# A change to a kernel

A Trainium2 kernel in raw Bass. Each change is traced through the code before it is run; then its result is given, and at the end why.

## The inputs

From the reference program:

~~~python
D_MODEL = 1024
BATCH = 1
SEQ = 1024
DEPTH = 2
GRID_W = 64
CTX_LEN = 256
HEAD_DIM = 64
ROPE_THETA = 10000.0
EPS = 1e-6
Q_BLOCK = 128
NEG_INF = -1e30
ATTN_SCALE = HEAD_DIM ** -0.5
A_HEADS = 8
A_KV_HEADS = 2
B_HEADS = 8
B_KV_HEADS = 2
B_WINDOW = 128
C_WIDTH = 512
C_CONV = 31
D_HEADS = 8
NA_KH = 8
NA_KW = 16
A_Q = A_HEADS * HEAD_DIM
A_KV = A_KV_HEADS * HEAD_DIM
B_Q = B_HEADS * HEAD_DIM
B_KV = B_KV_HEADS * HEAD_DIM
D_W = D_HEADS * HEAD_DIM
EVEN_WIDTHS = (A_Q, A_KV, A_KV, A_Q, B_Q, B_KV, B_KV, B_Q)
ODD_WIDTHS = (C_WIDTH, C_WIDTH, C_WIDTH, D_W, D_W, D_W, D_W)
EVEN_IN = sum(EVEN_WIDTHS)
ODD_IN = sum(ODD_WIDTHS)
EVEN_MIX = A_Q + B_Q
ODD_MIX = C_WIDTH + D_W
DEPTH_2 = 1
CHUNK = 64
N_MIXERS = 4
GLA_HEADS = 4
GLA_DK = (D_MODEL // 2) // GLA_HEADS
GLA_DV = D_MODEL // GLA_HEADS
GLA_GATE_RANK = 16
GLA_TAU = 16.0
GLA_IN = 2 * GLA_HEADS * GLA_DK + 2 * GLA_HEADS * GLA_DV + GLA_GATE_RANK
POOL_WINDOWS = (2, 4, 8, 16)
POOL_GROUPS = len(POOL_WINDOWS)
def setup_inputs(seed=0):
    out = dict(first_inputs(seed))
    for name, value in second_inputs(seed + 1).items():
        if name != "x":
            out[name + "_2"] = value
    return out
def setup_inputs(seed=0):
    import zlib
    import numpy as np
    out = dict(_drawn_inputs(seed))
    spreads = {}
    factors = {'mod_b': 3.976,
     'norm_g': 5.072,
     'a_q_gain': 8.0,
     'a_k_gain': 8.0,
     'b_sink': 8.0,
     'c_dw_b': 8.0,
     'c_ln_g': 7.54,
     'c_ln_b': 8.0,
     'd_rpb': 8.0,
     'ffn_norm_w_2': 4.266,
     'final_norm_w_2': 2.838,
     'gla_norm_w_2': 4.95,
     'ffn_conv_b_2': 4.321}
    for name, (base, spread) in spreads.items():
        noise = np.random.default_rng([zlib.crc32(name.encode()), seed]).standard_normal(out[name].shape)
        drawn = base * np.exp(spread * noise) if base else spread * noise
        out[name] = __import__('jax').numpy.asarray(drawn.astype(out[name].dtype))
    for name, factor in factors.items():
        out[name] = (out[name] * factor).astype(out[name].dtype)
    return out
~~~

## The kernel

This version passes the check below. Parts that the changes do not touch are left out, as marked.

~~~python
from contextlib import ExitStack
import concourse.bass as bass
from concourse import mybir
from concourse.alu_op_type import AluOpType as ALU
ACT = mybir.ActivationFunctionType
F32 = mybir.dt.float32
AX_X = mybir.AxisListType.X
P = 128
LAT, CTX, D = 1024, 256, 1024
TOK = LAT + CTX
KT = D // P
BANK = 512
SLOT = 3 * BANK
HEADS, DH, QT = 8, 64, LAT // P
EPS = 1e-6
WSLOTS = 4
UP_T, DOWN_K = 44, 22
GH, GDV, CHUNK, NCH = 4, 256, 64, LAT // 64
CONV = 31
PAD = CONV // 2
GRID = 64
# ... lines 22 to 28 stand in the diff
    GBASE[_n] = NW
    NW += _c
VEC = [("c", 16), ("mod_b", 48), ("norm_g", 16), ("q_gain", 1), ("k_gain", 1), ("sink", 8), ("conv_w", 4 * CONV),
       ("conv_b", 4), ("ln_g", 4), ("ln_b", 4), ("final_g", 8), ("mix_g", 8), ("ffn_g", 8), ("out_g", 8),
       ("gate_b", 4), ("gla_g", 8), ("ffn_w", 3 * UP_T), ("ffn_b", UP_T)]
VOFF, NV = {}, 0
for _n, _c in VEC:
    VOFF[_n] = NV
    NV += _c
RPB_ROWS, RPB_PAD = 20, 64
# ... lines 39 to 45 stand in the diff
            if ph == "evA" and m >= 1:
                out.append((ph, "ssq", m - 1))
        out += [(ph, "v", i) for i in range(TOK // P)]
        if ph == "evA":
            out.append((ph, "ssq", 4))
        out += [(ph, "gate", m) for m in range(4)]
    out += [("evO", "res", m) for m in range(KT)]
    out += [("n1", "nrm", 0)]
    for j in range(4):
        out += [("od", "cgl", j), ("od", "cv", j)]
    out += [("od", "v", i) for i in range(TOK // P)]
    out += [("od", "cg", j) for j in range(4)]
# ... lines 58 to 75 left out
TILES = product_tiles()
TINDEX = {key: t for t, key in enumerate(TILES)}
# ... lines 78 to 98 left out
def program(nc, wall, wdown, wglr, wgate2, vec, xl_in, xc_in, consts, ropes, bmask, dmask, rpb, out):
    with ExitStack() as ctx:
        def sb(name, shape):
            return ctx.enter_context(nc.sbuf_tensor(name, shape, F32))
        def sem(name):
            return ctx.enter_context(nc.semaphore(name))
        XL = sb("x_lat", [P, KT, LAT])
        XC = sb("x_ctx", [P, KT * CTX])
        XCv = XC[:, :].rearrange("p (k n) -> p k n", k=KT)
        CST = sb("consts", [P, 3 * P])
        IDENT, ONES, BONES = CST[:, 0:P], CST[:, P:2 * P], CST[:, 2 * P:3 * P]
        V = sb("vectors", [P, NV])
        SC = sb("silu_c", [P, KT, 2])
        MOD = sb("modulation", [P, 2, 24, 2])
        MA = sb("mod_scale", [P, 2, KT, 2])
        GQ = sb("q_gain_scaled", [P, 1])
# ... lines 115 to 117 left out
        MODRAW = sb("modulation_raw", [P, 24, 2])
        ARENA = 41760
        A = sb("arena", [P, ARENA])
        expanded = nc.dram_tensor("expanded_bias", (HEADS, RPB_ROWS, GRID, GRID), F32, kind="Internal").ap()
        ps = ctx.enter_context(nc.psum_tensor("ps", [P, 8 * BANK], F32))
        def area(off, *shape):
            n = 1
            for x in shape:
                n *= x
            assert off + n <= ARENA, (off, n)
            v = A[:, off:off + n]
            if len(shape) == 2:
                v = v.rearrange("p (a b) -> p a b", a=shape[0])
            return v
        def vcol(name, i=0, n=1):
            return V[:, VOFF[name] + i:VOFF[name] + i + n]
        W = area(0, WSLOTS, KT * P).rearrange("p s (k m) -> p s k m", k=KT)
# ... lines 135 to 138 left out
        ROPE = area(32256, 2, LAT)
        SCR = 34304
        SQ = area(SCR, 2, TOK)
        RS = area(SCR + 2 * TOK, TOK)
# ... lines 143 to 149 left out
        BT = area(4096, 2, HEADS * D_LOCAL)
# ... lines 151 to 156 left out
        SMASK = area(37888, LAT)
        S01 = area(38912, 2, LAT)
        STATE = area(40960, 2, GDV)
        ACTV = area(12288, DOWN_K, LAT)
        FACC = area(34816, 4, LAT)
        WD = [area(38912, DOWN_K, P), area(0, DOWN_K, P)]
        SG = area(36984, LAT)
        ZERO = area(41080, CTX)
        GSMALL_2 = XC[0:16, 0:512]
        GSMALL_W = XC[:, 512:512 + KT * 16]
        GSMALL_Wv = GSMALL_W.rearrange("p (k m) -> p k m", k=KT)
        def NSQ(ph, k):
            return {"n0": SQ, "n1": SQ, "n2": area(14336, 2, LAT), "n3": area(14336, 2, LAT),
                    "n4": area(12288, 2, LAT), "n5": area(4096, 2, LAT)}[ph][:, k % 2, :]
        def NRS(ph):
            return {"n0": RS, "n1": RS, "n2": area(18552, LAT), "n3": area(18552, LAT), "n4": area(14336, LAT),
                    "n5": area(6144, LAT)}[ph]
        def up_ffn(m):
            return m // 2 + (m % 2) * DOWN_K
        w_in = [sem(f"weights_in_slot{i}") for i in range(WSLOTS)]
        w_mod = sem("mod_weights_used")
        ps_ready = sem("product_ready")
        ps_free = [sem(f"product_slot{i}_free") for i in range(2)]
# ... lines 180 to 186 stand in the diff
        bmask_in = sem("band_mask_in")
        dmask_in = [sem(f"grid_mask_in{i}") for i in range(2)]
        bias_in = [sem(f"bias_rows_in{i}") for i in range(2)]
        bias_ready = sem("bias_ready")
# ... lines 191 to 198 stand in the diff
        x_done = sem("residual_written")
        sq_ready = sem("squares_ready")
        sq_used = sem("squares_summed")
# ... lines 202 to 237 left out
        def tile(ph, kind, i=0):
            t = TINDEX[(ph, kind, i)]
            return t, slot(t)
        NORM_CTX = ("n0", "n1")
# ... lines 242 to 244 left out
        SQU_BASE, b = {}, 0
# ... lines 246 to 248 left out
        SQ_BASE, HN_BASE, H_BASE = {}, {}, {}
# ... lines 250 to 316 left out
        for name, units in att_units.items():
            width = {"A": TOK, "B": 640, "D": D_LOCAL + CTX}[name]
            base = SCR if name != "D" else 14336
            at = {"units": units, "plan": attention_plan(units, HEADS),
                  "P": area(base, 2, width), "PT": area(base + 2 * width, 2, width),
                  "ON": area(base + 4 * width, BANK),
                  "gate": (lambda a, b: G[:, 0:4, a:b]) if name == "A" else
# ... lines 324 to 326 left out
            at["tb"] = [6 * BANK] if name == "A" else [6 * BANK, 2 * BANK]
            at["t_free"] = [sem(f"att{name}_t_free{i}") for i in range(len(at["tb"]))]
            for s in ("scores", "maxed", "exped", "t_ready", "pv", "normed", "sink_in", "sink_out", "mixed"):
# ... lines 330 to 335 stand in the diff
            nb = len(at["tb"])
            return at["t_free"][tg % nb], tg // nb + 1
        def tgs(at, u):
            return [x for st in at["plan"] for x in st["T"] if x[1] == u]
        def weights_done(g):
            ph = next(n for n, c in STREAM if GBASE[n] <= g < GBASE[n] + c)
            i = g - GBASE[ph]
# ... lines 343 to 349 stand in the diff
                key = ((ph, "cgl" if i % 2 == 0 else "cv", i // 2) if i < 8 else (ph, "v", TOK // P - 1) if i < 12 else
                       (ph, ("cg", "dq", "dk", "dg")[(i - 12) // 4], i % 4))
            elif ph == "gla":
# ... lines 353 to 356 left out
            else:
                key = (ph, "res", i)
            return ps_ready, TINDEX[key] + 1
        block = ctx.enter_context(nc.Block())
# ... lines 361 to 378 stand in the diff
                load_weight(g)
            for m in range(KT):
                if m == 0:
                    sp.wait_ge(gm_ready, 8)
                    sp.wait_ge(ps_ready, TINDEX[("glaO", "res", 0)] + 1)
                if m == 1:
                    sp.wait_ge(ps_ready, TINDEX[("up", "up", UP_T - 1)] + 1)
                if m >= 2:
                    sp.wait_ge(ps_ready, TINDEX[("down", "res", m - 2)] + 1)
                sp.dma_start(WD[m % 2], wdown[m].rearrange("p (k m) -> p k m", k=DOWN_K)).then_inc(down_in[m % 2], 16)
            for k in range(KT):
                sp.wait_ge(h_ready, H_READY_OUT + k + 1)
                sp.dma_start(out[:, k, :], XL[:, k, :]).then_inc(outs, 16)
# ... lines 392 to 397 stand in the diff
            for n in range(2):
                pool.wait_ge(qk_done, 5 * (n + 1))
                pool.tensor_copy(KZ[1][64:128, :], KZ[0][64:128, :]).then_inc(pool_done, 1)
# ... lines 401 to 403 left out
                pool.nop().then_inc(keys_ready, 1)
# ... lines 405 to 407 left out
            def bias(cls):
                s = cls % 2
                qt = D_CLASS.index(cls)
                if cls == 0:
                    pool.wait_ge(table_in, 16)
                    pool.wait_ge(ps_ready, TINDEX[("od", "dg", 3)] + 1)
                    pool.wait_ge(mix_ready, 4)
                if cls >= 2:
                    last = max(i for i in range(QT) if D_CLASS[i] == cls - 2)
                    pool.wait_ge(att["D"]["maxed"], (last + 1) * HEADS)
                for half in range(2):
                    e = D_BASE[qt] - 2 * qt - half + 7 + 2
                    for h in range(HEADS):
                        dst = BT[64 * half:64 * half + 64, s, h * D_LOCAL:(h + 1) * D_LOCAL].rearrange("p (r c) -> p r c", r=10)
                        src = expanded[h, e:e + 10].rearrange("r q k -> q r k")
                        pool.dma_start(dst, src).then_inc(bias_in[s], 16)
# ... lines 424 to 426 left out
                for h in range(HEADS):
                    dst = BT[:, s, h * D_LOCAL:(h + 1) * D_LOCAL]
                    pool.tensor_tensor(dst, dst, XC[:, s * D_LOCAL:(s + 1) * D_LOCAL], ALU.add).then_inc(bias_ready, 1)
# ... lines 430 to 435 left out
            pool.wait_ge(ps_ready, TINDEX[("odO", "res", KT - 1)] + 1)
# ... lines 437 to 443 left out
        def _(pe):
            def wait_slot(t):
                if t >= 2:
                    pe.wait_ge(ps_free[t % 2], t // 2)
            def wait_weight(g):
                pe.wait_ge(w_in[g % WSLOTS], 16 * (g // WSLOTS + 1))
            def product(key, g, rhs, chunks, k_ready=None):
                t, o = tile(*key)
                wait_weight(g)
                wait_slot(t)
                for k in range(KT):
                    if k_ready:
                        pe.wait_ge(*k_ready(k))
                    for c, n in chunks:
                        mm = pe.matmul(ps[:, o + c:o + c + n], W[:, g % WSLOTS, k, :], rhs(k, c, n),
                                       start=(k == 0), stop=(k == KT - 1))
                mm.then_inc(ps_ready, 1)
            full = ((0, 512), (512, 512), (LAT, CTX))
            lat = ((0, 512), (512, 512))
            def hrow(k, c, n):
                return H[:, k, c:c + n]
# ... lines 465 to 494 stand in the diff
                    t, o = tile(ph, "ssq", m)
                    wait_slot(t)
                    pe.wait_ge(sq_ready, SQ_BASE["evA"] + m + 1)
                    for c, n in full:
                        mm = pe.matmul(ps[:, o + c:o + c + n], BONES, SQ[:, m % 2, c:c + n], start=True, stop=True)
                    mm.then_inc(ps_ready, 1)
                for m in range(5):
                    product((ph, "qk", m), g0 + m, hrow, full, (lambda k: (h_ready, k + 1)) if first and m == 0 else None)
                    if first and m >= 1:
                        ssq(m - 1)
                wait_weight(g0 + 5)
                for i in range(TOK // P):
                    t, o = tile(ph, "v", i)
                    wait_slot(t)
                    for k in range(KT):
                        mm = pe.matmul(ps[:, o:o + P], H[:, k, i * P:(i + 1) * P], W[:, (g0 + 5) % WSLOTS, k, :],
                                       start=(k == 0), stop=(k == KT - 1))
                    mm.then_inc(ps_ready, 1)
# ... lines 513 to 519 stand in the diff
                for s in range(2):
                    pe.wait_ge(ps_free[s], (t_next + 1 - s) // 2)
                for st in at["plan"]:
                    def scores(i):
# ... lines 524 to 526 left out
                        if i == 0 and name == "D":
# ... lines 528 to 583 left out
            attention("A", TINDEX[("evB", "qk", 0)])
            pe.wait_ge(att["A"]["exped"], len(att["A"]["units"]))
            pe.wait_ge(att["A"]["mixed"], 10)
            even_half("evB", False)
            pe.wait_ge(qk_done, 10)
            pe.wait_ge(keys_ready, 2)
            pe.wait_ge(v_ready, 20)
            attention("B", TINDEX[("evO", "res", 0)])
# ... lines 592 to 606 stand in the diff
                for x, kind in enumerate(("cgl", "cv")):
                    first = j == 0 and x == 0
                    product(("od", kind, j), g0 + 2 * j + x, hrow, lat, (lambda k: (h_ready, 8 + k + 1)) if first else None)
            for i in range(4):
                wait_weight(g0 + 8 + i)
            for i in range(TOK // P):
                t, o = tile("od", "v", i)
                wait_slot(t)
                for k in range(KT):
                    mm = pe.matmul(ps[:, o:o + 512], H[:, k, i * P:(i + 1) * P], W[:, :, k, :],
                                   start=(k == 0), stop=(k == KT - 1))
                mm.then_inc(ps_ready, 1)
# ... lines 619 to 621 left out
            t, o = tile("od", "lnm")
# ... lines 623 to 627 left out
            mm.then_inc(ps_ready, 1)
            t, o = tile("od", "lnv")
            wait_slot(t)
            for j in range(4):
                pe.wait_ge(sq_ready, SQ_BASE["ln"] + j + 1)
                for c, n in lat:
                    mm = pe.matmul(ps[:, o + c:o + c + n], ONES, XC[:, c:c + n], start=(j == 0), stop=(j == 3))
                if j < 3:
                    mm.then_inc(sq_used, 1)
            mm.then_inc(ps_ready, 1)
            pe.wait_ge(g_ready, G_BASE["od_end"])
            attention("D", TINDEX[("odO", "res", 0)])
            pe.wait_ge(att["D"]["mixed"], QT)
# ... lines 641 to 648 left out
            g0 = GBASE["gla"]
# ... lines 650 to 657 left out
            mm.then_inc(ps_ready, 1)
            pe.wait_ge(glr_ready, 1)
            for m in range(4):
# ... lines 661 to 664 left out
                mm.then_inc(ps_ready, 1)
                if m % 2 == 0:
                    for i in range(4):
                        wait_weight(g0 + 4 + 2 * m + i)
                for n in range(4 * m, 4 * m + 4):
# ... lines 670 to 675 left out
                    mm.then_inc(ps_ready, 1)
# ... lines 677 to 688 left out
            for s in range(2):
                pe.wait_ge(ps_free[s], (tn + 1 - s) // 2)
# ... lines 691 to 717 left out
            for h in range(GH):
                t, o = tile("glaN", "ssq", h)
                wait_slot(t)
                for j in range(2):
                    pe.wait_ge(sq_ready, SQ_BASE["glaN"] + 2 * h + j + 1)
                    for c, n in lat:
                        mm = pe.matmul(ps[:, o + c:o + c + n], ONES, S01[:, 0, c:c + n], start=(j == 0), stop=(j == 1))
                    if j == 0:
                        mm.then_inc(sq_used, 1)
                mm.then_inc(ps_ready, 1)
# ... lines 728 to 733 left out
            for m in range(KT):
                t, o = tile("down", "res", m)
# ... lines 736 to 743 left out
                mm.then_inc(ps_ready, 1)
            norm_sums("n5")
        @block.scalar
        def _(act):
            count = [0]
            def link(ins):
                count[0] += 1
                ins.then_inc(act_done, 1)
                act.wait_ge(act_done, count[0])
            def ready(ph, kind, i=0):
                t, o = tile(ph, kind, i)
                act.wait_ge(ps_ready, t + 1)
                return t, o
            used = [0]
            def squares(ph):
                for k in range(KT):
                    if ph in X_BASE:
# ... lines 761 to 771 stand in the diff
            def modulate(layer, base):
                for k in range(KT):
                    act.wait_ge(hn, base + k + 1)
                    act.activation(H[:, k, LAT:TOK], H[:, k, LAT:TOK], ACT.Identity, bias=MOD[:, layer, k, 1:2],
# ... lines 776 to 782 stand in the diff
            act.wait_ge(mod_ready, 1)
            modulate(0, 0)
            def even_half(ph, first):
                for m in range(5):
                    t, o = ready(ph, "qk", m)
                    if first:
                        if m >= 2:
                            act.wait_ge(ps_ready, TINDEX[(ph, "ssq", m - 2)] + 1)
                        act.activation(QK[:, m, :], ps[:, o:o + TOK], ACT.Copy)
                        act.activation(SQ[:, m % 2, :], ps[:, o:o + TOK], ACT.Square).then_inc(sq_ready, 1)
                        act.wait_ge(sq_ready, SQ_BASE["evA"] + m + 1)
                        act.nop().then_inc(ps_free[t % 2], 1)
                        if m >= 1:
                            root("evA", m - 1, RS)
                    else:
                        act.activation(QK[:, m, :], ps[:, o:o + TOK], ACT.Copy,
                                       scale=scale_q if m < 4 else 1.0).then_inc(ps_free[t % 2], 1)
                        act.wait_ge(ps_free[t % 2], t // 2 + 1)
                        act.nop().then_inc(raw_ready, 1)
                if first:
                    root("evA", 4, RS)
                for m in range(4):
                    t, o = ready(ph, "gate", m)
                    act.activation(G[:, (0 if first else 4) + m, :], ps[:, o:o + TOK], ACT.Silu).then_inc(ps_free[t % 2], 1)
            def attention(name):
# ... lines 808 to 817 left out
                for n_st, st in enumerate(at["plan"]):
                    if name == "D" and n_st + 3 < len(units):
                        pad_queries(n_st + 3)
                    if st["X"] is not None:
# ... lines 822 to 828 left out
                        src = at["P"][:, u % 2, 0:c1 - c0] if masked else ps[:, o + c0:o + c1]
# ... lines 830 to 846 left out
            act.wait_ge(mod_ready, 2)
            modulate(1, 8)
            for j in range(4):
# ... lines 850 to 854 left out
                act.nop().then_inc(ps_free[t % 2], 1)
            def evac(key, dst, n, func=ACT.Copy, scale=1.0):
                t, o = ready(*key)
                act.activation(dst, ps[:, o:o + n], func, scale=scale).then_inc(ps_free[t % 2], 1)
                act.wait_ge(ps_free[t % 2], t // 2 + 1)
                act.nop().then_inc(g_ready, 1)
# ... lines 861 to 872 left out
            for j in range(4):
                act.wait_ge(ln_sub, j + 1)
                if j:
                    act.wait_ge(sq_used, SQU_BASE["ln"] + j)
                act.activation(XC[:, 0:LAT], U[:, j, PAD:PAD + LAT], ACT.Square).then_inc(sq_ready, 1)
            root("ln", 0, XC[:, LAT:2 * LAT])
            for j in range(4):
                act.wait_ge(ln_mul, j + 1)
                act.activation(U[:, j, PAD:PAD + LAT], U[:, j, PAD:PAD + LAT], ACT.Silu, bias=vcol("ln_b", j),
                               scale=vcol("ln_g", j)).then_inc(ln_act, 1)
# ... lines 883 to 891 left out
            act.activation(GLR[0:16, :], ps[0:16, o:o + LAT], ACT.Copy).then_inc(ps_free[t % 2], 1)
            act.wait_ge(ps_free[t % 2], t // 2 + 1)
            act.nop().then_inc(glr_ready, 1)
# ... lines 895 to 912 left out
            for h in range(GH):
                act.wait_ge(kt_ready, h + 1)
                act.activation(GKT[:, h, :], ps[:, TB:TB + LAT], ACT.Copy).then_inc(kt_free, 1)
# ... lines 916 to 923 left out
            for h in range(GH):
                for j in range(2):
                    if j:
                        act.wait_ge(sq_used, SQU_BASE["glaN"] + h + 1)
                    elif h:
                        act.wait_ge(ps_ready, TINDEX[("glaN", "ssq", h - 1)] + 1)
                    act.activation(S01[:, 0, :], HG[:, 2 * h + j, :], ACT.Square).then_inc(sq_ready, 1)
# ... lines 931 to 933 left out
            for m in range(UP_T):
# ... lines 935 to 938 left out
                act.activation(FACC[:, m % 4, :], ps[:, o:o + LAT], ACT.Identity, bias=vcol("ffn_b", i),
                               scale=vcol("ffn_w", 3 * i + 2)).then_inc(fa_ready, 1)
# ... lines 941 to 946 left out
        def _(dve):
            count = [0]
            def link(ins):
                count[0] += 1
                ins.then_inc(dve_done, 1)
                dve.wait_ge(dve_done, count[0])
            def ready(ph, kind, i=0):
                t, o = tile(ph, kind, i)
                dve.wait_ge(ps_ready, t + 1)
                return t, o
            def mean_square(name, i, o, t, rs, width, n):
                dve.tensor_scalar(rs, ps[:, o:o + width], 1.0 / n, EPS, ALU.mult, ALU.add).then_inc(ps_free[t % 2], 1)
                dve.wait_ge(ps_free[t % 2], t // 2 + 1)
# ... lines 960 to 970 stand in the diff
                        dve.tensor_tensor(H[:, k, 0:LAT], XL[:, k, :], rs[:, 0:LAT], ALU.mult).then_inc(hn, 1)
                    else:
                        dve.scalar_tensor_tensor(dst(k), XL[:, k, :], vcol(gain, k), rs, ALU.mult, ALU.mult).then_inc(h_ready, 1)
                if full:
# ... lines 975 to 992 stand in the diff
                    dve.wait_ge(qk_done, n_rope[0])
                n_rope[0] += 1
                x = QK[:, m, 0:LAT]
                link(dve.stream_shuffle(SW, x, [i ^ 1 for i in range(32)]))
                link(dve.tensor_tensor(x, x, ROPE[:, 0, :], ALU.mult))
                link(dve.tensor_tensor(SW, SW, ROPE[:, 1, :], ALU.mult))
                dve.tensor_tensor(x, x, SW, ALU.add).then_inc(qk_done, 1)
            def even_half(ph, first):
                if first:
                    dve.wait_ge(rope_in, 16)
                def qknorm(m):
                    t, o = ready(ph, "ssq", m)
                    mean_square("evA", m, o, t, RS, TOK, DH)
                    dve.wait_ge(sq_ready, SQ_BASE["evA"] + m + 1)
                    gain = GQ[:, 0:1] if m < 4 else vcol("k_gain")
                    link(dve.scalar_tensor_tensor(QK[:, m, :], QK[:, m, :], gain, RS, ALU.mult, ALU.mult))
                    rope(m)
                for m in range(5):
                    if first:
# ... lines 1012 to 1016 left out
                for i in range(TOK // P):
                    t, o = ready(ph, "v", i)
                    if not first and i == 0:
                        dve.wait_ge(att["A"]["pv"], 80)
# ... lines 1021 to 1026 stand in the diff
                at = att[name]
                units = at["units"]
                for st in at["plan"]:
                    if st["NORM"] is not None:
# ... lines 1031 to 1034 left out
                        if at["sink"]:
                            dve.wait_ge(at["sink_out"], g + 1)
                            link(dve.tensor_tensor(ST[:, s, 2, :], ST[:, s, 2, :], ST[:, s, 3, :], ALU.add))
# ... lines 1038 to 1047 left out
                    if st["OT"]:
# ... lines 1049 to 1056 left out
                        dve.engine_nop().then_inc(at["mixed"], 1)
                    if st["S"] is not None:
# ... lines 1059 to 1070 left out
                        else:
# ... lines 1072 to 1083 left out
                            else:
                                link(dve.tensor_tensor_reduce(pt, ps[:, o + c0:o + c1], un["mask"], 1.0, -3e38,
                                                              ALU.add, ALU.max, mx))
                        if at["sink"]:
                            dve.scalar_tensor_tensor(nm, mx, -1.0, NSINK[:, h:h + 1], ALU.mult, ALU.min).then_inc(at["maxed"], 1)
                            if h == HEADS - 1:
                                dve.wait_ge(at["maxed"], u + 1)
                                dve.tensor_tensor(ST[:, g % 2, 3, :], ST[:, g % 2, 1, :], vcol("sink", 0, 8), ALU.add)\
                                   .then_inc(at["sink_in"], 1)
            link(dve.tensor_scalar(NSINK[:, :], vcol("sink", 0, 8), -1.0, None, ALU.mult))
            even_half("evA", True)
            attention("A")
# ... lines 1096 to 1102 stand in the diff
                        dve.tensor_tensor(XL[:, m, :], ps[:, o:o + LAT], XL[:, m, :], ALU.add).then_inc(ps_free[t % 2], 1)
                    else:
                        if gated == 0:
                            dve.scalar_tensor_tensor(XCv[:, m, :], ps[:, o + LAT:o + TOK], MOD[:, 0, 16 + m, 1:2], XCv[:, m, :],
                                                     ALU.mult, ALU.add)
                        dve.scalar_tensor_tensor(XL[:, m, :], ps[:, o:o + LAT], MOD[:, gated, 16 + m, 0:1], XL[:, m, :],
# ... lines 1109 to 1121 stand in the diff
                t, o = ready("od", "cv", j)
                dve.wait_ge(sig_ready, j + 1)
                dve.tensor_tensor(U[:, j, PAD:PAD + LAT], ps[:, o:o + LAT], SG, ALU.mult).then_inc(ps_free[t % 2], 1)
                dve.wait_ge(ps_free[t % 2], t // 2 + 1)
                dve.engine_nop().then_inc(u_done, 1)
            for j in range(4):
# ... lines 1128 to 1131 left out
                link(dve.tensor_scalar(acc, U[:, j, 0:LAT], V[:, w:w + 1], vcol("conv_b", j), ALU.mult, ALU.add))
# ... lines 1133 to 1136 left out
            for j in range(4):
                dve.scalar_tensor_tensor(U[:, j, PAD:PAD + LAT], ps[:, o:o + LAT], -1.0 / 512, U[:, j, PAD:PAD + LAT],
                                         ALU.mult, ALU.add).then_inc(ln_sub, 1)
            dve.wait_ge(ln_sub, 4)
            dve.engine_nop().then_inc(ps_free[t % 2], 1)
            t, o = ready("od", "lnv")
# ... lines 1143 to 1147 left out
                dve.wait_ge(g_ready, G_BASE["cg"] + j + 1)
                dve.tensor_tensor(CG[:, j, :], CG[:, j, :], U[:, j, PAD:PAD + LAT], ALU.mult).then_inc(mix_ready, 1)
            dve.wait_ge(mix_ready, 4)
# ... lines 1151 to 1158 stand in the diff
                t, o = ready("gla", "z", m)
                if m:
                    dve.wait_ge(kd_ready, m)
                link(dve.tensor_scalar(S01[:, 0, :], ps[:, o:o + LAT], vcol("gate_b", m), None, ALU.add))
                dve.engine_nop().then_inc(ps_free[t % 2], 1)
                dve.engine_nop().then_inc(zb_ready, 1)
                dve.wait_ge(sp_ready, m + 1)
                link(dve.scalar_tensor_tensor(S01[:, 1, :], S01[:, 0, :], 0.0, S01[:, 1, :], ALU.min, ALU.subtract))
                link(dve.tensor_tensor_scan(S01[:, 0, :], SMASK, S01[:, 1, :], 0.0, ALU.mult, ALU.add))
                gs = S01[:, 0, :].rearrange("p (c s) -> p c s", s=CHUNK)
                dve.tensor_tensor(S01[:, 1, :].rearrange("p (c s) -> p c s", s=CHUNK),
                                  gs[:, :, CHUNK - 1:CHUNK].to_broadcast([P, NCH, CHUNK]), gs, ALU.subtract).then_inc(gc_ready, 1)
# ... lines 1171 to 1173 left out
            for i in range(GH * NCH):
# ... lines 1175 to 1183 left out
                else:
                    dve.scalar_tensor_tensor(STATE[:, i % 2, :], STATE[:, (i - 1) % 2, :], DEC[:, h, c:c + 1], kv,
                                             ALU.mult, ALU.add).then_inc(st_ready, 1)
            for h in range(GH):
                t, o = ready("glaN", "ssq", h)
                if h:
                    dve.wait_ge(gm_ready, 2 * h)
                mean_square("glaN", h, o, t, S01[:, 1, :], LAT, GDV)
                for j in range(2):
# ... lines 1193 to 1199 stand in the diff
                i = up_ffn(m)
                dve.wait_ge(fa_ready, m + 1)
                link(dve.scalar_tensor_tensor(FACC[:, m % 4, 1:LAT], ps[:, o:o + LAT - 1], vcol("ffn_w", 3 * i + 1),
                                              FACC[:, m % 4, 1:LAT], ALU.mult, ALU.add))
                dve.scalar_tensor_tensor(FACC[:, m % 4, 2:LAT], ps[:, o:o + LAT - 2], vcol("ffn_w", 3 * i),
                                         FACC[:, m % 4, 2:LAT], ALU.mult, ALU.add).then_inc(fc_ready, 1)
                dve.wait_ge(fc_ready, m + 1)
                dve.engine_nop().then_inc(ps_free[t % 2], 1)
# ... lines 1208 to 1214 stand in the diff
    import concourse.bacc as bacc
    from concourse.bass_utils import run_bass_kernel_spmd as run
    x = {k: np.asarray(v) for k, v in inputs.items()}
    def tiles(w):
        k, m = w.shape
        return w.reshape(k // P, P, m // P, P).transpose(2, 1, 0, 3).reshape(m // P, P, k)
    def cols(v):
        return v.reshape(-1, P).T
# ... lines 1223 to 1228 left out
    order = np.concatenate([np.arange(h * DH, (h + 1) * DH) for t in range(4) for h in (t, t + 4)])
    ev = {s: np.concatenate([parts[s + "q"][:, order], parts[s + "k"], parts[s + "v"], parts[s + "g"]], axis=1) for s in "ab"}
    od = tiles(x["od_w_in"][0])
# ... lines 1232 to 1239 stand in the diff
        np.stack([t for pair in zip(up[:DOWN_K], up[DOWN_K:]) for t in pair])])
    wdown = tiles(x["ffn_w_down_2"][0])
    wglr = x["gla_w_in_2"][0][:, 3072:].reshape(KT, P, 16).transpose(1, 0, 2).reshape(P, KT * 16)
    vec = np.concatenate([
        np.stack([cols(x["c"][0]), cols(x["c_ctx"])], axis=2).reshape(P, 16),
        cols(x["mod_b"].reshape(-1)), cols(x["norm_g"].reshape(-1)),
        np.tile(x["a_q_gain"][0], 2)[:, None], np.tile(x["a_k_gain"][0], 2)[:, None],
        np.broadcast_to(x["b_sink"][0][None], (P, 8)),
        x["c_dw_w"][0].reshape(CONV, 4, P).transpose(2, 1, 0).reshape(P, 4 * CONV), cols(x["c_dw_b"][0]),
# ... lines 1249 to 1260 left out
    ropes = np.stack([np.cos(ang).T[pair], np.sin(ang).T[pair] * sign], axis=1).astype(f)
# ... lines 1262 to 1290 left out
~~~

## The check

Each version is built for the chip and then run in the instruction-level simulator with its race detector on. The run must end, and the outputs must be finite and agree with the reference within bounds. A version can fail by a data race, a semaphore race, a deadlock, NaN or inf, wrong values, a read of memory that it has not written, or a refusal by the build. The simulator fills memory that was never written with NaN and refuses most reads of bytes that still belong to an earlier tile. The race detector takes semaphore waits and drains, with what follows from them, as order. Queue order serves between TensorE's matmuls and transposes, except in the row-tile case below; on another engine it does not order a compute instruction's write after an earlier compute instruction's read, whatever the distance. It also counts as data races, when nothing orders them, two engines on one PSUM bank and 32-partition quadrant, reads included; two matmuls from different row tiles of one tiling mode into one bank and quadrant; and two Pool instructions in which different Q7 cores both read or both write the same 16 partitions, the cores being counted from each operand's start partition. A wait on an engine's compute instruction covers its earlier compute instructions. Most reads of SBUF or PSUM bytes last written under another tensor's name are refused, padding included.

## Change 1, to the kernel above

~~~diff
--- before.py
+++ after.py
@@ -22,7 +22,8 @@
 D_LOCAL = 10 * GRID
 D_BASE = [min(max(2 * j - 4, 0), 6) for j in range(QT)]
 D_CLASS = [0, 1, 2, 2, 2, 2, 3, 4]
-STREAM = [("mod0", 24), ("evA", 10), ("evB", 10), ("evO", 8 + 24), ("od", 28), ("odO", 8),
+MOD0 = 16
+STREAM = [("mod0", MOD0), ("evA", 10), ("evB", 10 + 8), ("evO", 8 + 24), ("od", 28), ("odO", 8),
           ("gla", 24), ("glaO", 8), ("up", UP_T)]
 GBASE, NW = {}, 0
 for _n, _c in STREAM:
@@ -39,7 +40,7 @@
 def RPB_AT(h, e):
     return RPB_PAD + (h * RPB_ROWS + e) * 31 + 15
 def product_tiles():
-    out = [("mod0", "mod", 0), ("n0", "nrm", 0)]
+    out = [("n0", "nrm", 0), ("mod0", "mod", 0)]
     for ph in ("evA", "evB"):
         for m in range(5):
             out.append((ph, "qk", m))
@@ -180,7 +181,8 @@
         dve_done = sem("dve_step")
         act_done = sem("act_step")
         pool_done = sem("pool_step")
-        loads = sem("first_loads")
+        first_loads = sem("vectors_and_constants_in")
+        x_in = [sem(f"residual_pair{i}_in") for i in range(KT // 2)]
         rope_in = sem("rope_in")
         table_in = sem("bias_table_expanded")
         small_in = sem("gla_small_in")
@@ -191,8 +193,8 @@
         down_in = [sem(f"down_weights_in{i}") for i in range(2)]
         silu_c = sem("silu_c_ready")
         mod_ready = sem("modulation_ready")
-        mod1_ready = sem("layer1_modulation_sums_ready")
-        mod1_free = sem("layer1_modulation_sums_read")
+        late_mod_read = sem("late_modulation_sums_read")
+        rows_in_sbuf = sem("modulation_rows_in_sbuf")
         keys_ready = sem("keys_of_each_half_ready")
         q_padded = sem("queries_padded")
         pads_zeroed = sem("query_pads_zeroed")
@@ -330,6 +332,11 @@
                 at[s] = sem(f"att{name}_{s}")
             att[name] = at
         TB, OB = 6 * BANK, 7 * BANK
+        MROW = area(14336, MOD0 * P)[0:2, :]
+        def mod_rows(m, n=1):
+            q, r = divmod(m, 4)
+            b = (TB if q == 3 else tile("mod0", "mod")[1] + q * BANK) + r * P
+            return ps[0:2, b:b + n * P]
         def tbank(at, tg):
             return at["tb"][tg % len(at["tb"])]
         def tfree(at, tg):
@@ -343,7 +350,10 @@
             if ph == "mod0":
                 return w_mod, i + 1
             if ph == "evO":
-                return (ps_ready, TINDEX[(ph, "res", i // 4)] + 1) if i % 4 == 0 else (mod1_ready, i // 4 + 1)
+                return (ps_ready, TINDEX[(ph, "res", i // 4)] + 1) if i % 4 == 0 else (w_mod, MOD0 + 8 + i - i // 4)
+            if ph == "evB" and i >= 6:
+                m, r = divmod(i - 6, 3)
+                return (ps_ready, TINDEX[(ph, "gate", m)] + 1) if r == 0 else (w_mod, MOD0 + 2 * m + r)
             if ph in ("evA", "evB"):
                 key = (ph, "qk", i) if i < 5 else (ph, "v", TOK // P - 1) if i == 5 else (ph, "gate", i - 6)
             elif ph == "od":
@@ -361,18 +371,18 @@
         @block.sync
         def _(sp):
             for dst, src in ((V[:, :], vec), (CST[:, :], consts)):
-                sp.dma_start(dst, src).then_inc(loads, 16)
+                sp.dma_start(dst, src).then_inc(first_loads, 16)
             def load_weight(g):
                 if g >= WSLOTS:
                     s, v = weights_done(g - WSLOTS)
                     sp.wait_ge(s, v)
                 sp.dma_start(A[:, (g % WSLOTS) * 1024:(g % WSLOTS + 1) * 1024], wall[g]).then_inc(w_in[g % WSLOTS], 16)
-            for g in range(WSLOTS):
-                load_weight(g)
-            sp.dma_start(XL[:, :, :], xl_in).then_inc(loads, 16)
-            sp.dma_start(XCv, xc_in).then_inc(loads, 16)
-            sp.dma_start(ROPE, ropes).then_inc(rope_in, 16)
-            for g in range(WSLOTS, NW):
+            for k in range(0, KT, 2):
+                sp.dma_start(XL[:, k:k + 2, :], xl_in[:, k:k + 2, :]).then_inc(x_in[k // 2], 16)
+                sp.dma_start(XCv[:, k:k + 2, :], xc_in[:, k:k + 2, :]).then_inc(x_in[k // 2], 16)
+            for g in range(NW):
+                if g == MOD0:
+                    sp.dma_start(ROPE, ropes).then_inc(rope_in, 16)
                 if g == GBASE["evO"]:
                     sp.wait_ge(qk_done, 10)
                     sp.dma_start(BM, bmask).then_inc(bmask_in, 16)
@@ -392,6 +402,7 @@
             sp.wait_ge(outs, 16 * KT)
         @block.gpsimd
         def _(pool):
+            pool.wait_ge(w_mod, MOD0)
             src = bass.AP(rpb.tensor, RPB_AT(0, 0), [[31, HEADS * RPB_ROWS], [-1, GRID], [1, GRID]])
             pool.dma_start(expanded.rearrange("h r q k -> (h r) q k"), src).then_inc(table_in, 16)
             pool.memset(KZ[1][0:64, :], 0.0).then_inc(pool_done, 1)
@@ -465,30 +476,41 @@
             def norm_sums(ph):
                 t, o = tile(ph, "nrm")
                 wait_slot(t)
-                for k in range(KT):
-                    pe.wait_ge(sq_ready, SQ_BASE[ph] + k + 1)
-                    for c, n in (full if ph in NORM_CTX else lat):
-                        mm = pe.matmul(ps[:, o + c:o + c + n], ONES, NSQ(ph, k)[:, c:c + n], start=(k == 0), stop=(k == KT - 1))
-                    if k < KT - 1:
-                        mm.then_inc(sq_used, 1)
+                pe.wait_ge(sq_used, SQU_BASE[ph] + KT - 1)
+                for c, n in (full if ph in NORM_CTX else lat):
+                    mm = pe.matmul(ps[:, o + c:o + c + n], ONES, NRS(ph)[:, c:c + n], start=True, stop=True)
                 mm.then_inc(ps_ready, 1)
             def group_sums(ph, i, mat, parts, chunks, o, sqs):
                 for j in range(parts):
                     for c, n in chunks:
                         mm = pe.matmul(ps[:, o + c:o + c + n], mat, sqs(j)[:, c:c + n], start=(j == 0), stop=(j == parts - 1))
                 return mm
-            pe.wait_ge(loads, 64)
+            pe.wait_ge(first_loads, 32)
             pe.wait_ge(silu_c, 1)
             t, o = tile("mod0", "mod")
-            for m in range(24):
+            for m in range(MOD0):
+                if m == MOD0 // 2:
+                    norm_sums("n0")
                 wait_weight(m)
                 for k in range(KT):
-                    mm = pe.matmul(ps[:, o + 2 * m:o + 2 * m + 2], W[:, m % WSLOTS, k, :], SC[:, k, :],
-                                   start=(k == 0), stop=(k == KT - 1))
+                    mm = pe.matmul(mod_rows(m), SC[:, k, :], W[:, m % WSLOTS, k, :], start=(k == 0), stop=(k == KT - 1))
                 mm.then_inc(w_mod, 1)
-            pe.wait_ge(w_mod, 24)
-            pe.nop().then_inc(ps_ready, 1)
-            norm_sums("n0")
+            for m in range(MOD0):
+                if m % 4 == 0:
+                    pe.wait_ge(rows_in_sbuf, m // 4 + 1)
+                mm = pe.transpose(ps[:, OB + 2 * m:OB + 2 * m + 2], MROW[:, m * P:(m + 1) * P], IDENT[0:2, 0:2])
+            mm.then_inc(ps_ready, 1)
+            n_late = [0]
+            def late_modulation(gs):
+                if n_late[0]:
+                    pe.wait_ge(late_mod_read, n_late[0])
+                n_late[0] += 1
+                for i, g in enumerate(gs):
+                    wait_weight(g)
+                    for k in range(KT):
+                        mm = pe.matmul(ps[:, TB + 2 * i:TB + 2 * i + 2], W[:, g % WSLOTS, k, :], SC[:, k, :],
+                                       start=(k == 0), stop=(k == KT - 1))
+                    mm.then_inc(w_mod, 1)
             def even_half(ph, first):
                 g0 = GBASE[ph]
                 def ssq(m):
@@ -513,7 +535,10 @@
                 if first:
                     ssq(4)
                 for m in range(4):
-                    product((ph, "gate", m), g0 + 6 + m, hrow, full)
+                    g = g0 + 6 + (m if first else 3 * m)
+                    product((ph, "gate", m), g, hrow, full)
+                    if not first:
+                        late_modulation((g + 1, g + 2))
             def attention(name, t_next):
                 at = att[name]
                 units = at["units"]
@@ -592,15 +617,7 @@
             pe.wait_ge(att["B"]["mixed"], 10)
             for m in range(KT):
                 product(("evO", "res", m), GBASE["evO"] + 4 * m, lambda k, c, n: G[:, k, c:c + n], full)
-                if m:
-                    pe.wait_ge(mod1_free, m)
-                for i in range(3):
-                    g = GBASE["evO"] + 4 * m + 1 + i
-                    wait_weight(g)
-                    for k in range(KT):
-                        mm = pe.matmul(ps[:, TB + 2 * i:TB + 2 * i + 2], W[:, g % WSLOTS, k, :], SC[:, k, :],
-                                       start=(k == 0), stop=(k == KT - 1))
-                mm.then_inc(mod1_ready, 1)
+                late_modulation([GBASE["evO"] + 4 * m + 1 + i for i in range(3)])
             norm_sums("n1")
             g0 = GBASE["od"]
             for j in range(4):
@@ -761,11 +778,14 @@
                         act.wait_ge(x_done, X_BASE[ph] + k + 1)
                     if ph == "n3":
                         act.wait_ge(h_ready, 16 + k + 1)
-                    if k >= 2:
-                        act.wait_ge(sq_used, SQU_BASE[ph] + k - 1)
+                    if ph == "n0":
+                        act.wait_ge(x_in[k // 2], 32)
+                    if k >= 3:
+                        act.wait_ge(sq_used, SQU_BASE[ph] + k - 2)
+                    dst = NSQ(ph, k) if k else NRS(ph)
                     if ph in NORM_CTX:
-                        act.activation(NSQ(ph, k)[:, LAT:TOK], XCv[:, k, :], ACT.Square)
-                    act.activation(NSQ(ph, k)[:, 0:LAT], XL[:, k, :], ACT.Square).then_inc(sq_ready, 1)
+                        act.activation(dst[:, LAT:TOK], XCv[:, k, :], ACT.Square)
+                    act.activation(dst[:, 0:LAT], XL[:, k, :], ACT.Square).then_inc(sq_ready, 1)
             def root(name, i, rs):
                 act.wait_ge(ms_ready, MS_BASE[name] + i + 1)
                 act.activation(rs, rs, ACT.Sqrt).then_inc(sd_ready, 1)
@@ -776,7 +796,7 @@
                                    scale=MA[:, layer, k, 1:2])
                     act.activation(H[:, k, 0:LAT], H[:, k, 0:LAT], ACT.Identity, bias=MOD[:, layer, k, 0:1],
                                    scale=MA[:, layer, k, 0:1]).then_inc(h_ready, 1)
-            act.wait_ge(loads, 64)
+            act.wait_ge(first_loads, 32)
             act.activation(SC[:, :, :], vcol("c", 0, 16).rearrange("p (k a) -> p k a", a=2), ACT.Silu).then_inc(silu_c, 1)
             squares("n0")
             root("n0", 0, NRS("n0"))
@@ -960,11 +980,21 @@
                 dve.engine_nop().then_inc(ms_ready, 1)
                 dve.wait_ge(sd_ready, MS_BASE[name] + i + 1)
                 link(dve.reciprocal(rs, rs))
-            def norm(ph, gain=None, dst=None):
+            def add_squares(ph, k):
+                if k == 0:
+                    return
+                w = TOK if ph in NORM_CTX else LAT
+                dve.wait_ge(sq_ready, SQ_BASE[ph] + k + 1)
+                if k >= 2:
+                    dve.wait_ge(sq_used, SQU_BASE[ph] + k - 1)
+                dve.tensor_tensor(NRS(ph)[:, 0:w], NRS(ph)[:, 0:w], NSQ(ph, k)[:, 0:w], ALU.add).then_inc(sq_used, 1)
+            def norm(ph, gain=None, dst=None, meanwhile=None):
                 t, o = ready(ph, "nrm")
                 full = ph in NORM_CTX
                 rs = NRS(ph)
                 mean_square(ph, 0, o, t, rs, TOK if full else LAT, D)
+                if meanwhile:
+                    meanwhile()
                 for k in range(KT):
                     if full:
                         dve.tensor_tensor(H[:, k, LAT:TOK], XCv[:, k, :], rs[:, LAT:TOK], ALU.mult)
@@ -975,18 +1005,24 @@
                     dve.wait_ge(hn, 8 * int(ph[1]) + 8)
                 else:
                     dve.wait_ge(h_ready, 8 * int(ph[1]) + 8)
-            def finish_mod(layer, src):
-                mb = vcol("mod_b", 24 * layer, 24).unsqueeze(2).to_broadcast([P, 24, 2])
-                link(dve.tensor_tensor(MOD[:, layer], src, mb, ALU.add))
+            def finish_mod(layer, n, src):
+                mb = vcol("mod_b", 24 * layer, n).unsqueeze(2).to_broadcast([P, n, 2])
+                link(dve.tensor_tensor(MOD[:, layer, 0:n, :], src, mb, ALU.add))
                 ng = vcol("norm_g", 8 * layer, 8).unsqueeze(2).to_broadcast([P, KT, 2])
                 dve.scalar_tensor_tensor(MA[:, layer], MOD[:, layer, 8:16, :], 1.0, ng, ALU.add, ALU.mult).then_inc(mod_ready, 1)
-            dve.wait_ge(loads, 64)
+            def first_modulation():
+                for q in range(MOD0 // 4):
+                    dve.wait_ge(w_mod, 4 * q + 4)
+                    dve.tensor_copy(MROW[:, 4 * q * P:4 * (q + 1) * P], mod_rows(4 * q, 4)).then_inc(rows_in_sbuf, 1)
+                t, o = ready("mod0", "mod")
+                finish_mod(0, MOD0, ps[:, OB:OB + 2 * MOD0].rearrange("p (m a) -> p m a", a=2))
+                dve.wait_ge(mod_ready, 1)
+                dve.engine_nop().then_inc(ps_free[t % 2], 1)
+            dve.wait_ge(first_loads, 32)
             link(dve.tensor_scalar(GQ[:, :], vcol("q_gain"), scale_q, None, ALU.mult))
-            t, o = ready("mod0", "mod")
-            finish_mod(0, ps[:, o:o + 48].rearrange("p (m a) -> p m a", a=2))
-            dve.wait_ge(mod_ready, 1)
-            dve.engine_nop().then_inc(ps_free[t % 2], 1)
-            norm("n0")
+            for k in range(KT):
+                add_squares("n0", k)
+            norm("n0", meanwhile=first_modulation)
             n_rope = [0]
             def rope(m):
                 if n_rope[0]:
@@ -1021,6 +1057,12 @@
                     dve.tensor_copy(VE[:, i, :], ps[:, o:o + P]).then_inc(ps_free[t % 2], 1)
                     dve.wait_ge(ps_free[t % 2], t // 2 + 1)
                     dve.engine_nop().then_inc(v_ready, 1)
+                for m in range(0 if first else 4):
+                    dve.wait_ge(w_mod, MOD0 + 2 * m + 2)
+                    dve.tensor_tensor(MOD[:, 0, MOD0 + 2 * m:MOD0 + 2 * m + 2, :],
+                                      ps[:, TB:TB + 4].rearrange("p (m a) -> p m a", a=2),
+                                      vcol("mod_b", MOD0 + 2 * m, 2).unsqueeze(2).to_broadcast([P, 2, 2]), ALU.add)\
+                       .then_inc(late_mod_read, 1)
                 if first:
                     qknorm(4)
             def attention(name):
@@ -1096,7 +1138,7 @@
             even_half("evB", False)
             dve.wait_ge(bmask_in, 16)
             attention("B")
-            def residual(ph, gated):
+            def residual(ph, gated, next_norm):
                 for m in range(KT):
                     t, o = ready(ph, "res", m)
                     if gated is None:
@@ -1109,13 +1151,17 @@
                                                  ALU.mult, ALU.add).then_inc(ps_free[t % 2], 1)
                     dve.wait_ge(ps_free[t % 2], t // 2 + 1)
                     dve.engine_nop().then_inc(x_done, 1)
+                    if m:
+                        add_squares(next_norm, m - 1)
                     if ph == "evO":
-                        dve.wait_ge(mod1_ready, m + 1)
+                        dve.wait_ge(w_mod, MOD0 + 8 + 3 * m + 3)
                         dve.tensor_copy(MODRAW[:, 3 * m:3 * m + 3, :], ps[:, TB:TB + 6].rearrange("p (m a) -> p m a", a=2))\
-                           .then_inc(mod1_free, 1)
-            residual("evO", 0)
-            dve.wait_ge(mod1_free, KT)
-            finish_mod(1, MODRAW[:, :, :])
+                           .then_inc(late_mod_read, 1)
+                add_squares(next_norm, KT - 1)
+            dve.wait_ge(late_mod_read, 4)
+            residual("evO", 0, "n1")
+            dve.wait_ge(late_mod_read, 4 + KT)
+            finish_mod(1, 24, MODRAW[:, :, :])
             norm("n1")
             dve.wait_ge(u_zero, 2)
             for j in range(4):
@@ -1151,8 +1197,10 @@
             dve.wait_ge(g_ready, G_BASE["od_end"])
             link(dve.memset(ZERO, 0.0))
             attention("D")
-            residual("odO", 1)
+            residual("odO", 1, "n2")
             norm("n2", "final_g", lambda k: XL[:, k, :])
+            for k in range(KT):
+                add_squares("n3", k)
             norm("n3", "mix_g", lambda k: HG[:, k, :])
             dve.wait_ge(pool_done, 7)
             for m in range(4):
@@ -1193,7 +1241,7 @@
                     x = HG[:, 2 * h + j, :]
                     link(dve.scalar_tensor_tensor(x, x, vcol("gla_g", 2 * h + j), S01[:, 1, :], ALU.mult, ALU.mult))
                     dve.tensor_tensor(GR[:, 2 * h + j, :], GR[:, 2 * h + j, :], x, ALU.mult).then_inc(gm_ready, 1)
-            residual("glaO", None)
+            residual("glaO", None, "n4")
             norm("n4", "ffn_g", lambda k: HG[:, k, :])
             for m in range(UP_T):
                 t, o = tile("up", "up", m)
@@ -1208,7 +1256,7 @@
                 if m % 2 == 1:
                     dve.wait_ge(fs_ready, m // 2 + 1)
                     dve.tensor_tensor(ACTV[:, m // 2, :], FACC[:, (m - 1) % 4, :], FACC[:, m % 4, :], ALU.mult).then_inc(fm_ready, 1)
-            residual("down", None)
+            residual("down", None, "n5")
             norm("n5", "out_g", lambda k: XL[:, k, :])
 def kernel(**inputs):
     import numpy as np
@@ -1232,8 +1280,10 @@
     cv, cgl, cg, dq, dk, dv, dg = (od[4 * i:4 * i + 4] for i in range(7))
     gla = tiles(x["gla_w_in_2"][0][:, :3072])
     up = tiles(x["ffn_w_up_2"][0])
+    mod0, evb = tiles(x["mod_w"][0]), tiles(ev["b"])
     wall = np.concatenate([
-        tiles(x["mod_w"][0]), tiles(ev["a"]), tiles(ev["b"]),
+        mod0[:MOD0], tiles(ev["a"]), evb[:6],
+        np.concatenate([evb[6:, None], mod0[MOD0:].reshape(4, 2, P, D)], axis=1).reshape(-1, P, D),
         np.concatenate([tiles(x["ev_w_out"][0])[:, None], tiles(x["mod_w"][1]).reshape(KT, 3, P, D)], axis=1).reshape(-1, P, D),
         np.stack([t for pair in zip(cgl, cv) for t in pair]), dv, cg, dq, dk, dg, tiles(x["od_w_out"][0]),
         gla[4:8], gla[8:16], gla[0:4], gla[16:24], tiles(x["gla_w_out_2"][0]),
~~~

### Trace

1. Diff order.
- Streams: `mod0` falls from 24 weights to 16 and `evB` grows to 18. In `product_tiles`, n0 `nrm` becomes tile 0 and `mod` tile 1.
- Semaphores: `first_loads`, `x_in[4]`, `late_mod_read` and `rows_in_sbuf` are new. `loads`, `mod1_ready` and `mod1_free` go.
- `MROW` is rows 0:2 of arena 14336..16384. `mod_rows` places rows in PSUM slot 1 or `TB`.
- `weights_done`: `w_mod` counts for the late modulation tiles.
- SP: pairwise residual loads, ROPE at g=16. Pool: a wait on `w_mod`.
- PE: `norm_sums` becomes one ONES matmul over `NRS(ph)`. Modulation is rows plus 16 transposes into `OB`. `late_modulation` uses `TB`.
- ACT `squares`: k=0 writes `NRS(ph)`, the rest write `NSQ`.
- DVE: `add_squares` accumulates into `NRS(ph)` and increments `sq_used`. `norm` gains `meanwhile`; `finish_mod`, `first_modulation`, the evB late reads and `residual(..., next_norm)` are new or altered.
- Host: `wall` is reordered.

2. Weight order and counts. The host places evb[:6], then a gate tile with two mod0 tiles, four times. PE uses `g0 + 6 + 3 * m` for the gate and g+1, g+2 for modulation. For m=0, `(w_mod, MOD0 + 2*m + r)` gives 17 and 18; for m=3, 23 and 24. PE increments `w_mod` once per late tile, so these match. For evO, `MOD0 + 8 + i - i//4` gives 25 at i=1, 28 at i=5 and 48 at i=31, which are 24 plus the ordinal 1, 4 and 24. DVE waits `MOD0 + 8 + 3*m + 3`: 27 at m=0, 48 at m=7. All agree.

3. First modulation. The output is `ps[0:2, b:b+128]`, the stationary operand `SC[:, k, :]` is [128,2] and the moving operand is a [128,128] weight, so the shapes are legal. Within the printed lines, tile 1 is the odd slot: q=0..2 take its three banks and q=3 takes `TB`. Each group of eight matmuls finishes before the next begins in its bank, so a later `start` clears only written-bits that no open group needs, by the Trainium skill's PSUM page. Does DVE's copy collide with PE? It waits `w_mod` 4q+4, and PE is by then in the following bank. The transposes wait `rows_in_sbuf` m//4+1 and write `OB`, which DVE reads only after `ps_ready`. `IDENT[0:2, 0:2]` fits K=2. No collision here.

4. Does `norm_sums("n0")` at m=8 deadlock? It needs `sq_used` 7 from DVE, which needs `sq_ready` from ACT, which needs `x_in` and `first_loads`. SP issues those before any weight. DVE enters `first_modulation` only after `ready("n0","nrm")`, and PE emits that before m=8. No cycle.

5. `add_squares` on one norm. ACT k=0 fills `NRS`, k=1 slot 1, k=2 slot 0. ACT at k=3 waits `sq_used` base+1, the add that read slot 1; at k=7 it waits base+5, the add of k=5. DVE at k=1 waits `sq_ready` base+2, covering the `NRS` fill too; at k=2 it waits `sq_used` base+1, its own first add, which the relaxed same-engine read needs. At k=7 it waits base+6. PE waits base+7. The count is 7 per norm, as with the old KT-1 increments. Inside one norm this is ordered.

6. `late_modulation` in `TB`. PE waits `late_mod_read` n before the next group. The evB group of m=3 is not waited for directly before attention B; is `TB` still being read when B writes transposes there? B's transposes depend on the exponentials, which depend on DVE's `maxed` increments. Those follow the late reads on DVE, and a wait on an engine's compute instruction covers its earlier compute instructions. The bank is free.

7. ACT now writes `NRS(ph)` at k=0, where formerly only DVE wrote it in `mean_square`, after its own previous uses. For n0 the region is fresh. For n1, `RS` is 36864..38144 and attention B's `ON` is 36864..37376. ACT waits `x_done`, which follows the evO product, issued after `mixed` 10. The overlap is closed. For n2 and n4, the contents at 18552 and 14336 under the running residual products stand in left-out lines, so nothing is concluded there. n5 at 6144 lies outside `ACTV` (12288 up) and both `WD` buffers.

8. n3 remains. `NRS` maps both n2 and n3 to `area(18552, LAT)`. The n3 squares carry `if ph == "n3": act.wait_ge(h_ready, 16 + k + 1)`. `norm("n2", "final_g", lambda k: XL[:, k, :])` runs on DVE, for k=0..7, `scalar_tensor_tensor(dst(k), XL[:, k, :], vcol(gain, k), rs, ...)` with `.then_inc(h_ready, 1)`, and `rs` is `NRS("n2")`. n0 and n1 account for 16, so n2's increments take `h_ready` to 17..24.

At k=0 ACT waits `h_ready` 17, which says only that n2's k=0 product is complete. It then issues `act.activation(dst[:, 0:LAT], XL[:, 0, :], ACT.Square)` with `dst = NRS("n3")`, the same 1024 columns, on all 128 partitions.

DVE still has to read `rs` for k=1..7. Does anything hold ACT until those reads finish? The `x_in` branch is n0 only. The `sq_used` wait begins at k=3 and, for n3, concerns n3's own adds, too late for this write. DVE's closing `dve.wait_ge(h_ready, 24)` restrains DVE, not ACT. Before the change the k=0 square went to `NSQ("n3", 0)` at 14336, and the 18552 area was touched again only by DVE after n2, so a wait per k was sufficient.

ACT and DVE are separate engines with no order beyond semaphores. The write at k=0 is therefore unordered with seven reads. ACT's caller lines are left out, but the printed per-k wait leaves the write at threshold 17.

9. Consequence on values: n2's scale for k=1..7 could become squares of x. `XL` would then be wrong too, but the race is met at the access itself.

10. Forecast. Steps 2 to 6 close. Step 8 is a write-after-read between ACT and DVE on arena columns 18552..19576, present whatever the timing, since no printed semaphore orders it. The detector should report it before any output is compared, so a data race ranks above wrong values.

Verdict before the run: it fails with a data race (chance of passing: 4 in 100).

### Result

The version failed with a data race.

~~~text
RaceCondition: Single-core race (core 0)
WRITE(arena) without proper synchronization with prior op READ(arena) which is PE instruction #5302, but this WRITE is only synchronized with PE instructions through #5301.
Prior Instruction I-7718 :  PE Matmult wait:S[product_slot1_free]>=45 out=[dt.float32@ps_set+1536:[[4096, 128], [1, 512]]] in=[dt.float32@arena_set+18552:[[41760, 128], [1, 512]], dt.float32@arena_set+1024:[[41760, 128], [1, 128]]] start_tensor_calc=True stop_tensor_calc=False tile_size=(128, 128) tile_position=(0, 0) 
Current Instruction I-11569 : ACT Activation wait:S[residual_written]>=9 out=[dt.float32@arena_set+18552:[[41760, 128], [1, 1024]]] in=[dt.float32@x_lat_set:[[8192, 128], [1, 1024]], 0, 1, 0] func=ActivationFunctionType.Square  update:S[squares_ready]++1
~~~

## Trying a fix

PE's prior read of arena 18552 uses weight address 1024. `GBASE["odO"]` is 104, so that is slot 1, product 1; likely `CG` starts at 18552. ACT's current write waits `residual_written` 9: evO supplied 8, so only product 0 is covered. It is n2's k=0 square. The line `dst = NSQ(ph, k) if k else NRS(ph)` put it on an operand that products 1 to 7 still read. Step 7 left n2 open; step 8's n3 write against n2's `rs` reads is a second fault. n2's running sum needs columns free during odO, distinct from n3's. Attention D's `P`, `PT` and `ON` span 14336..18432 and are finished after `mixed`; above the squares, 16384 and 17408 fit. Moving both keeps squares overlapped with products, which a late wait would not.

~~~diff
--- before.py
+++ after.py
@@ -171,5 +171,5 @@
                     "n4": area(12288, 2, LAT), "n5": area(4096, 2, LAT)}[ph][:, k % 2, :]
         def NRS(ph):
-            return {"n0": RS, "n1": RS, "n2": area(18552, LAT), "n3": area(18552, LAT), "n4": area(14336, LAT),
+            return {"n0": RS, "n1": RS, "n2": area(16384, LAT), "n3": area(17408, LAT), "n4": area(14336, LAT),
                     "n5": area(6144, LAT)}[ph]
         def up_ffn(m):
~~~

The n2 sum takes 16384..17408 and n3 takes 17408..18432, apart from the squares, `CG` and each other, so both overwrites vanish. No semaphore count changes. PE waits for attention D's `mixed` before odO, which orders the old scratch uses. The risk is left-out Pool or GLA code that touches these columns early, or n4's sum at 14336 beside running glaO products; its squares just below were already safe there, so that is likely free. Chance of passing: 84 in 100.

The patched version passed the check.

The run confirms that moving both sums cures the fault; the patched version was not run on a chip. It adds no wait and gives up no overlap. The `n3` move was not tested alone, so it is not proven separately. That `CG` starts at 18552 was a guess at left-out lines.

## Why change 1 failed

The rule is in the check: a write must be ordered after another engine's earlier read by waits or drains. In the kernel before the change, the first `n2` write to these columns was DVE's `mean_square`, after `ready("n2", "nrm")`, whose sums PE issues behind all eight products. A chip is harmed: the Trainium skill's architecture page says engines run unsynchronised, and later products would likely read squares as their operand.

The trace in hindsight. The reported pair was missed: step 7 left `n2` at 18552 open ("nothing is concluded there"), resting on left-out lines, and the result settles that doubt. Step 8 decided the forecast with a second race, `n3`'s k=0 square against `n2`'s remaining reads of `rs`. By the code it is real and follows later; it was not run alone, and the patched version separates the two areas.

Step 7 is false in "formerly only DVE wrote it": ACT's `root` also wrote it, `act.activation(rs, rs, ACT.Sqrt)`. Step 8 is false in "touched again only by DVE after n2" for the same reason: `root` for `n3` wrote there.

To carry over. When a running sum moves the first write of a scratch area from after a phase's last product to its first residual, check every reader of those columns in that phase, and whether the previous norm still reads the same columns.
